# A change to a kernel

A Trainium2 kernel in Tile. Each change is traced through the code before it is run; then its result is given, and at the end why.

## The inputs

From the reference program:

~~~python
D_MODEL = 1024
BATCH = 1
SEQ = 256
DEPTH = 2
N_MIXERS = 2
HEAD_DIM = 64
N_HEADS = D_MODEL // HEAD_DIM
N_RWKV = (DEPTH + 1) // 2
N_MOBA = DEPTH // 2
DECAY_LORA = max(32, int(round(1.8 * D_MODEL ** 0.5 / 32)) * 32)
AAA_LORA = max(32, int(round(1.8 * D_MODEL ** 0.5 / 32)) * 32)
GATE_LORA = max(32, int(round(0.6 * D_MODEL ** 0.8 / 32)) * 32)
GN_EPS = HEAD_DIM * 1e-5
MOBA_BLOCK = 256
MOBA_TOPK = 3
Q_CHUNK = 128
ROPE_THETA = 10000.0
D_FF = -(-8 * D_MODEL // (3 * 256)) * 256
ALPHA = (2 * DEPTH) ** 0.25
BETA = (8 * DEPTH) ** -0.25
LN_EPS = 1e-5
kernel_name = 'rwkv7_moba_deepnorm_hybrid'
_drawn_inputs = setup_inputs
def setup_inputs(seed: int = 0) -> dict:
    key = jax.random.key(seed)
    ks = iter(jax.random.split(key, 32))
    C, H, N, F = D_MODEL, N_HEADS, HEAD_DIM, D_FF
    nrm = lambda shape, s: jax.random.normal(next(ks), shape, jnp.float32) * s
    return {
        'x': nrm((BATCH, SEQ, C), 1.0),
        'rwkv_mu': jax.random.uniform(next(ks), (N_RWKV, 6, C), jnp.float32),
        'rwkv_w_rkv': nrm((N_RWKV, 3, C, C), C ** -0.5),
        'rwkv_w0': jax.random.uniform(next(ks), (N_RWKV, C), jnp.float32, -5.0, 0.5),
        'rwkv_w1': nrm((N_RWKV, C, DECAY_LORA), C ** -0.5),
        'rwkv_w2': nrm((N_RWKV, DECAY_LORA, C), 0.5 * DECAY_LORA ** -0.5),
        'rwkv_a0': nrm((N_RWKV, C), 0.1),
        'rwkv_a1': nrm((N_RWKV, C, AAA_LORA), C ** -0.5),
        'rwkv_a2': nrm((N_RWKV, AAA_LORA, C), 0.5 * AAA_LORA ** -0.5),
        'rwkv_g1': nrm((N_RWKV, C, GATE_LORA), C ** -0.5),
        'rwkv_g2': nrm((N_RWKV, GATE_LORA, C), GATE_LORA ** -0.5),
        'rwkv_k_k': 0.85 + nrm((N_RWKV, C), 0.05),
        'rwkv_k_a': 1.0 + nrm((N_RWKV, C), 0.05),
        'rwkv_r_k': nrm((N_RWKV, H, N), 0.1),
        'rwkv_gn_g': 1.0 + nrm((N_RWKV, C), 0.05),
        'rwkv_gn_b': nrm((N_RWKV, C), 0.02),
        'rwkv_w_o': nrm((N_RWKV, C, C), BETA * C ** -0.5),
        'moba_w_qkv': nrm((N_MOBA, C, 3 * C), C ** -0.5),
        'moba_w_o': nrm((N_MOBA, C, C), BETA * C ** -0.5),
        'ffn_w_in': nrm((DEPTH, C, 2 * F), C ** -0.5),
        'ffn_w_down': nrm((DEPTH, F, C), BETA * F ** -0.5),
        'ln_mix_g': 1.0 + nrm((DEPTH, C), 0.05),
        'ln_mix_b': nrm((DEPTH, C), 0.02),
        'ln_ffn_g': 1.0 + nrm((DEPTH, C), 0.05),
        'ln_ffn_b': nrm((DEPTH, C), 0.02),
    }
def setup_inputs(seed=0):
    import zlib
    import numpy as np
    out = dict(_drawn_inputs(seed))
    spreads = {}
    factors = {'rwkv_w1': 8.0,
     'rwkv_w2': 8.0,
     'rwkv_a0': 6.288,
     'rwkv_k_k': 8.0,
     'rwkv_k_a': 5.326,
     'rwkv_gn_g': 6.049,
     'rwkv_gn_b': 8.0}
    for name, (base, spread) in spreads.items():
        noise = np.random.default_rng([zlib.crc32(name.encode()), seed]).standard_normal(out[name].shape)
        drawn = base * np.exp(spread * noise) if base else spread * noise
        out[name] = __import__('jax').numpy.asarray(drawn.astype(out[name].dtype))
    for name, factor in factors.items():
        out[name] = (out[name] * factor).astype(out[name].dtype)
    return out
~~~

## The kernel

This version passes the check below. Parts that the changes do not touch are left out, as marked.

~~~python
import math
from contextlib import ExitStack
import concourse.bass as bass
import concourse.tile as tile
from concourse import mybir
from concourse._compat import with_exitstack
F32 = mybir.dt.float32
F32R = mybir.dt.float32r
AF = mybir.ActivationFunctionType
ALU = mybir.AluOpType
AX = mybir.AxisListType
PSUM = bass.MemoryType.PSUM
D = 1024
T = 256
H = 16
HD = 64
KT = D // 128
FF = 2816
NJ = FF // 128
C = 64
NC = T // C
ALPHA = 4.0 ** 0.25
LN_EPS = 1e-5
GN_EPS = HD * 1e-5
DEC = math.exp(-0.5)
SCALE = HD ** -0.5
HALF = (slice(0, 64), slice(64, 128))
TOK = (slice(0, 128), slice(128, 256))
W1AT = (1, 2)
NATAT = 3
DUMMY = 0
NSLOT = 24
AZW = "T"
RAW, SPL = 3, 4
FIRST = 2
TAIL = (4, 5)
AHEAD = 0.2
INFLIGHT = 4
TICK, WARM = 10.24 / 3, 3060
MARGIN = 0.85
FILLS = (0, 2, 1, 2, 1, 2, 3, 0)
FILLI = (1, 2, 0, 1)
FREE = 10
LAG = 4
KPS = 1
W2AT = 1
SELAT = 5
SPLITR = True
LATE = 0.93
FENCE = True
GQ = -1
GW = 'back'
HELD = 1
RING = True
WIDE = (slice(0, 512), slice(512, 1024))
NARROW = (slice(0, 512), slice(512, 768), slice(768, 1024))
LAST = ((WIDE, WIDE), (WIDE, NARROW))
OUTS = (1, 1)
OFF = ('ka', 'kk1', 'xxv')
MIXR = 'dve'
MIXA = "dve"
BON = 'pool'
BONW = 'T'
ORDERED = False
PL = {'wo1': [], 'in1': [], 'qkv': [7, 11], 'wo0': [], 'k': [], 'r': [], 'v': [2, 3, 4, 5, 6, 7], 'g2': [0, 1], 'w2': [], 'in0': [5]}
LATER = {'in0': {0: 'x10', 1: 'x10'}, 'qkv': {3: 'n10', 4: 'x21', 5: 'x21', 6: 'x21'}, 'in1': {0: 'n20', 1: 'x30', 2: 'x30', 3: 'x30'}}
LD = {}
MIXV = 'pool'
MIXG = 'pool'
def LEADS(specs):
    res, n = {}, {}
    for i, x in enumerate(specs):
        k = n[x[0]] = n.get(x[0], -1) + 1
        if x[0] in LD:
            a, b, c = LD[x[0]]
            if a <= k < b:
                res[i] = c
    return res
def AFTER(specs):
    res, n = {}, {}
    for i, x in enumerate(specs):
        k = n[x[0]] = n.get(x[0], -1) + 1
        if k in LATER.get(x[0], ()):
            res[i] = LATER[x[0]][k]
    return res
def POOLED(specs):
    res, n = set(), {}
    for i, x in enumerate(specs):
        k = n[x[0]] = n.get(x[0], -1) + 1
        if k in PL.get(x[0], ()):
            res.add(i)
    return res
MU, W0, A0, KK, KA, RK, GNG, GNB = 0, 48, 56, 64, 72, 80, 88, 96
ORDER = mybir.DependencyInfo(mybir.DependencyClass.NoSync, mybir.DependencyReason.DATA)
class Stream:
    def __init__(self, engines, wp, slot, specs, I, gates):
        self.sync, self.act, self.dve, self.pool = engines
        self.pooled, self.hold = POOLED(specs), {}
        self.lead = LEADS(specs)
        self.later, self.ev = AFTER(specs), None
        self.wp, self.slot, self.specs, self.I, self.gates = wp, slot, specs, I, gates
        self.nl = self.nu = 0
        self.raw, self.sp, self.freed, self.done, self.ring = {}, {}, {}, {}, []
        self.split = [Event() for _ in specs]
        self.used = [Event() for _ in range(len(specs) + 1)]
    def load(self, upto):
        while self.nl < len(self.specs) and (self.nl < upto or self.specs[self.nl][1] == "native"):
            i = self.nl
            name, kind, a, b, rows, src = self.specs[i]
            if kind == "native":
                raw = self.slot([1024], f"nat{i}")
            else:
                raw = self.wp.tile([128, 1024], F32, tag="raw", name=f"raw{i}", bufs=RAW)
            v = raw[:rows, :a * b].rearrange("p (a b) -> p a b", a=a)
            if kind != "native":
                self.ring.append(i)
                if len(self.ring) > RAW:
                    self.I.clk.floor = max(self.I.clk.floor, self.freed.get(self.ring[-RAW - 1], 0.0))
            self.sync.dma_start(v, src.rearrange("p (a b) -> p a b", a=a))
            self.raw[i] = v
            self.nl += 1
    def run(self):
        for i, (name, kind, a, b, rows, src) in enumerate(self.specs):
            if i > 0 and self.specs[i - 1][1] == "raw":
                yield self.used[i]
            self.load(i + RAW)
            lead = self.lead.get(i, SPL - 1)
            if i >= lead:
                yield self.used[i - lead]
            r = self.raw.pop(i)
            if kind in ("native", "raw"):
                self.sp[i] = r
                self.I.reach(self.split[i], r)
                continue
            hl = []
            for t in ("hi", "lo")[:1 if kind in ("stack", "cast") else 2]:
                if kind in ("keep", "cast"):
                    x = self.slot([1024], f"{t}{i}", F32R)
                else:
                    x = self.wp.tile([128, 1024], F32R, tag=t, name=f"{t}{i}", bufs=SPL)
                hl.append(x[:rows, :a * b].rearrange("p (a b) -> p a b", a=a))
            if kind in ("split", "stack") and i >= SPL:
                yield self.done[i - SPL]
            if i in self.hold:
                yield self.hold[i]
            if name in self.gates:
                yield self.gates[name]
            yield r
            if kind in ("stack", "cast"):
                (self.pool.tensor_copy if kind == "cast" else self.act.copy)(out=hl[0], in_=r)
                yield hl[0]
                x = slice(rows // 3 * 2, rows)
                if kind == "stack":
                    (self.pool if i in self.pooled else self.dve).tensor_tensor(hl[0][x], r[x], hl[0][x].bitcast(F32), ALU.subtract)
                self.freed[i] = self.I.clk.ready(hl[0])
                self.sp[i] = hl
                self.I.reach(self.split[i], hl[0])
                continue
            n = 2 if name == "wo0" else 1
            c = b // n
            if i in self.later:
# ... lines 162 to 165 left out
            for j in range(n):
                self.act.copy(out=hl[0][:, :, j * c:(j + 1) * c], in_=r[:, :, j * c:(j + 1) * c])
                yield hl[0][:, :, j * c:(j + 1) * c]
                (self.pool if i in self.pooled else self.dve).tensor_tensor(hl[1][:, :, j * c:(j + 1) * c], r[:, :, j * c:(j + 1) * c],
                                       hl[0][:, :, j * c:(j + 1) * c].bitcast(F32), ALU.subtract)
            self.freed[i] = self.I.clk.ready(hl[1])
            self.sp[i] = hl
            self.I.reach(self.split[i], hl[1])
    def low(self, i, r, hl, n):
        yield self.ev(self.later[i])
        yield hl[0]
        c = r.shape[-1] // n
        for j in range(n):
            self.dve.tensor_tensor(hl[1][:, :, j * c:(j + 1) * c], r[:, :, j * c:(j + 1) * c],
                                   hl[0][:, :, j * c:(j + 1) * c].bitcast(F32), ALU.subtract)
        self.freed[i] = self.I.clk.ready(hl[1])
        self.sp[i] = hl
        self.I.reach(self.split[i], hl[1])
    def get(self, name):
        n = self.nu
        assert self.specs[n][0] == name, (self.specs[n][0], name)
        self.nu += 1
        self.I.reach(self.used[n])
        self.done[n - 1] = self.I.clk.free.get("PE", 0.0)
        self.freed.setdefault(n - 1, self.done[n - 1])
        yield self.split[n]
        return self.sp.pop(n)
TABLES = {AF.Sigmoid: ("sigmoid",), AF.Tanh: ("sigmoid", "exp", "silu"), AF.Exp: ("exp",), AF.Sqrt: ("sqrt",),
          AF.Silu: ("silu",)}
class Clock:
    def __init__(self):
        self.free, self.written, self.floor = {"DMA": 0.0, "ACT": 0.6, "POOL": 0.6}, {}, 0.0
        self.queue = 0.584
        self.table, self.ordered = None, ORDERED
        self.columns = {}
    @staticmethod
    def region(x):
        pitch, n = x.ap[0]
        p0, lo = divmod(x.offset, pitch)
        dims = sorted(((st, m) for st, m in x.ap[1:] if m > 1), reverse=True)
        span = [1 + sum((m - 1) * st for st, m in dims[i:]) for i in range(2)]
        period = dims[0][0] if dims and span[1] < dims[0][0] else 0
        return x.name, (p0, p0 + n, lo, lo + span[0], period, lo % period if period else 0, span[1])
    @staticmethod
    def meets(a, b):
        if a[0] >= b[1] or b[0] >= a[1] or a[2] >= b[3] or b[2] >= a[3]:
            return False
        if a[4] and a[4] == b[4]:
            d = (b[5] - a[5]) % a[4]
            return d < a[6] or a[4] - d < b[6]
        return True
    def ready(self, *aps):
        t = 0.0
        for x in aps:
            name, r = self.region(x)
            t = max([t] + [w for q, w in self.written.get(name, ()) if self.meets(q, r)])
        return t
    def write(self, x, t):
        name, r = self.region(x)
        old = [q for q in self.written.get(name, ()) if not (r[0] <= q[0][0] and q[0][1] <= r[1] and r[2] <= q[0][2]
                                                             and q[0][3] <= r[3] and not r[4])]
        self.written[name] = [q for q in old if q[0] != r] + [(r, t)]
    def low(self, t):
        tick = int(t / TICK)
        return self.columns.get(tick, 0.0) < MARGIN * WARM * (t / TICK - tick)
# ... lines 231 to 278 left out
class Engine:
    def __init__(self, tc, eng, name, clk):
        self.tc, self.eng, self.name, self.clk, self.last, self.held = tc, eng, name, clk, None, None
    def __getattr__(self, op):
        f = getattr(self.eng, op)
        def call(*args, **kw):
            ins = f(*args, **kw).ins
            self.clk.charge(self.name, op, args, kw)
            if op != "dma_start":
                held = self.last if self.clk.ordered else self.held
                if held is not None:
                    self.tc.add_manual_dep(ins, held.name, ORDER, reason="order of issue")
                self.last = ins
        return call
    def fence(self):
        if FENCE:
            self.held = self.last
class Event:
    def __init__(self):
        self.t = None
class Issue:
    def __init__(self, clk):
        self.clk, self.now, self.parts, self.n = clk, 0.0, [], 0
    def add(self, rank, gen, thin=False):
        self.parts.append([rank, self.n, 0.0, gen, self.clk.floor, thin])
        self.n += 1
    def reach(self, ev, *aps):
        ev.t = max(self.now, self.clk.ready(*aps))
    def idle(self, eng):
        return lambda: self.clk.free.get(eng, 0.0) - AHEAD
    def after(self, aps, fn, *args, rank=0):
        def part():
            yield aps
            fn(*args)
        self.add(rank, part())
    def when(self, y):
        if isinstance(y, Event):
            return y.t
        if callable(y):
            return y()
        if isinstance(y, (int, float)):
            return y
        return self.clk.ready(*(y if isinstance(y, (tuple, list)) else (y,)))
# ... lines 322 to 334 left out
def weight_specs(a):
    assert FIRST <= LAG <= min(TAIL)
    specs = []
    def s1(name, key, idx, kind="split", cols=128):
        specs.append((name, kind, KT, cols, 128, a[key][idx]))
    def s2(name, key, cb, kind="split"):
        for q in range(4):
            specs.append((name, kind, 2, 512, 128, a[key][cb * 4 + q]))
    def ffn(i):
        for n in range(2 * FIRST):
            specs.append((f"in{i}", "split", 4, 256, 128, a[f"w_if{i}"][n]))
        for j in range(FIRST, NJ):
            for u in range(2):
                s1(f"in{i}", f"w_in{i}", (j - FIRST) * 2 + u)
            if LAG <= j < NJ - TAIL[i] + LAG:
                specs.append((f"down{i}", "split", 1, 1024, 128, a[f"w_dn{i}"][j - LAG]))
        for j in range(NJ - TAIL[i], NJ):
            specs.append((f"down{i}", "keep", 1, 1024, 128, a[f"w_dn{i}"][j]))
# ... lines 353 to 372 left out
    for q in range(4):
        for cb in range(2):
            specs.append(("wo1", "keep" if HELD <= q and not (RING and q >= 2) else "split", 2, 512, 128, a["w_o1"][cb * 4 + q]))
    ffn(1)
    return specs
@with_exitstack
def trunk(ctx, tc, a, out):
# ... lines 380 to 383 left out
    const = ctx.enter_context(tc.tile_pool(name="const", bufs=1))
    wp = ctx.enter_context(tc.tile_pool(name="wp", bufs=2))
    sm = ctx.enter_context(tc.tile_pool(name="sm", bufs=2))
    tp = ctx.enter_context(tc.tile_pool(name="tp", bufs=NSLOT))
    pp = ctx.enter_context(tc.tile_pool(name="pp", bufs=8, space=PSUM))
    l0 = ctx.enter_context(ExitStack())
    early = ctx.enter_context(ExitStack())
    ep = early.enter_context(tc.tile_pool(name="ep", bufs=8))
    uid, pools = [0], {}
    def nm(s):
        uid[0] += 1
        return f"{s}{uid[0]}"
    def bank(name):
        return pp.tile([128, 512], F32, tag="ps", name=nm(name))
    def slot(shape, name, dtype=F32):
        return tp.tile([128] + shape, dtype, tag="t4", name=nm(name))
    def early_slot(shape, name, dtype=F32):
        return ep.tile([128] + shape, dtype, tag="e4", name=nm(name))
    def half_slot(name, dtype=F32):
        return sm.tile([128, 2, T], dtype, tag="w2", name=nm(name), bufs=6)
    I = Issue(clk)
    E = {}
    def ev(name):
        return E.setdefault(name, Event())
    W = Stream((sync, act, dve, pool), wp, slot, weight_specs(a), I, {"wo0": ev(GW), **({"qkv": ev(f"hs0{NJ - 1 - GQ}")} if GQ >= 0 else {})})
    W.ev = ev
    for i in range(2):
        at = [n for n, x in enumerate(W.specs) if x[0] == f"in{i}"][0]
        nxt = [n for n in range(at + 2 * FIRST, len(W.specs)) if W.specs[n][1] == "split"]
        for n in range(4 if i == 0 else 0):
            W.hold[at + n] = ev(f"held2{n}")
        for n in range(2 * FIRST):
            W.hold[nxt[n]] = ev(f"held{i}{n}")
    def mm(ps, lhsT, rhs, start, stop, **kw):
        pe.matmul(ps, lhsT, rhs, start=start, stop=stop, **kw)
    def tr(ps, src):
        pe.transpose(ps, src, ident)
    def table(fn, after):
        t = sm.tile([128, 1], F32, tag="tbl", name=nm("tbl"))
        act.activation(t, after, fn, bias=eps_ln, scale=0.0)
    eps_ln = const.tile([128, 1], F32, name="eps_ln")
    pool.memset(eps_ln, LN_EPS)
    eps_gn = const.tile([128, 1], F32, name="eps_gn")
    pool.memset(eps_gn, GN_EPS)
    table(AF.Sigmoid, eps_ln)
    vec = const.tile([128, 104], F32, name="vec")
# ... lines 430 to 443 left out
    cst = const.tile([128, 514], F32, name="cst")
# ... lines 445 to 448 left out
    ommu = const.tile([128, 48], F32, name="ommu")
    dve.tensor_scalar(ommu, vec[:, 0:48], -1.0, 1.0, ALU.mult, ALU.add)
    omka = const.tile([128, 8], F32, name="omka")
    dve.tensor_scalar(omka, vec[:, KA:KA + 8], -1.0, 1.0, ALU.mult, ALU.add)
    selrk = const.tile([128, KT, 2], F32, name="selrk")
    def pieces(new=slot):
        return [(new([4, T], "xhi", F32R), new([4, T], "xlo", F32R)) for _ in range(2)]
    def wide_pieces():
        return [slot([2, 2, T], "xw", F32R) for _ in range(4)]
    def split(hi, lo, src, done=None, eng=dve):
        yield src
        act.copy(out=hi, in_=src)
        yield hi
        eng.tensor_tensor(lo, src, hi.bitcast(F32), ALU.subtract)
        if done is not None:
            done()
    def count(n, fn):
        left = [n]
        def call():
            left[0] -= 1
            if left[0] == 0:
                fn()
        return call
    def c4(x):
        return x.rearrange("p a (c t) -> p a c t", c=NC)
    def on(name):
        return pool if name in OFF else dve
    def a2(ps):
        return ps.rearrange("p (a t) -> p a t", a=2)
    def mm_s1(ps, w, xs, name=None):
        n = 0
        for k in range(KT):
            if name is not None and k % 2 == 0:
                yield ev(f"{name}{k // 2}")
            xh, xl = xs[k // 4]
            for ww, xx in ((w[0], xh), (w[1], xh), (w[0], xl)):
                mm(ps, ww[:, k, :], xx[:, k % 4, :], start=(n == 0), stop=(n == 3 * KT - 1))
                n += 1
            if k % 4 == 3:
                yield 0.0
    def mm_wide(ps, w, xs):
        for k in range(KT):
            x = xs[k // 2][:, k % 2].rearrange("p a t -> p (a t)")
            mm(ps, w[0][:, k, :], x, start=(k == 0), stop=(k == KT - 1), skip_group_check=True)
            mm(ps[:, :T], w[1][:, k, :], x[:, :T], start=False, stop=(k == KT - 1), skip_group_check=True)
            if k % 4 == 3:
                yield 0.0
    def mm_s2(ps, w, xs, k0, half, first, last):
        n = 0
        for kk in range(2):
            xh, xl = xs[(k0 + kk) // 4]
            k = (k0 + kk) % 4
            for ww, xx in ((w[0], xh), (w[1], xh), (w[0], xl)):
                mm(ps, xx[:, k, TOK[half]], ww[:, kk, :], start=(first and n == 0), stop=(last and n == 5))
                n += 1
    def load_gb(g_, b_):
        res = []
        for src in (g_, b_):
            t = slot([D], "gb")
            act.dma_start(t, bass.AP(tensor=src.tensor, offset=src.offset, ap=[[0, 128], [1, D]]))
            res.append(t)
        return res
    def turn(src, q, name):
        ps = bank(name)
        for k in range(4):
            tr(ps[:, k * 128:(k + 1) * 128], src[:, (q * 4 + k) * 128:(q * 4 + k + 1) * 128])
        return ps.rearrange("p (k t) -> p k t", k=4)
    def layer_norm(hps, x, gb, cuts, done, end=None):
        g, b = gb
        st = sm.tile([128, 3, 6], F32, tag="lnst", name=nm("lnst"))
        for n, sl in enumerate(cuts):
            h = hps[n][:, :sl.stop - sl.start]
            yield h
            dve.scalar_tensor_tensor(x[:, sl], x[:, sl], ALPHA, h, ALU.mult, ALU.add)
            dve.bn_stats(st[:, n, :], x[:, sl])
        mv = sm.tile([128, 2], F32, tag="lnmv", name=nm("lnmv"))
        dve.bn_aggr(mv, st[:, :len(cuts), :])
        rs = sm.tile([128, 1], F32, tag="lnrs", name=nm("lnrs"))
        yield mv
        act.activation(rs, mv[:, 1:2], AF.Sqrt, bias=eps_ln, scale=1.0)
        dve.scalar_tensor_tensor(x[:, :512], x[:, :512], mv[:, 0:1], g[:, :512], ALU.subtract, ALU.mult)
        yield rs
        dve.reciprocal(rs, rs)
        for cb in range(2):
            sl = slice(cb * 512, cb * 512 + 512)
            if cb == 1:
                dve.scalar_tensor_tensor(x[:, sl], x[:, sl], mv[:, 0:1], g[:, sl], ALU.subtract, ALU.mult)
            dve.scalar_tensor_tensor(x[:, sl], x[:, sl], rs, b[:, sl], ALU.mult, ALU.add)
            done(cb)
            if cb == 1 and end is not None:
                dve.fence()
                I.reach(end, x)
            yield 0.0
    def norm_and_turn(ev_in, hps, x, gb, xs, half, done, cuts, end=None, gate=None):
        yield ev_in
        if len(xs) == 4:
            parts = [(x[:, :, 0, TOK[half]], x[:, :, 1, TOK[half]]) for x in xs]
        else:
            parts = [(x[0][:, :, TOK[half]], x[1][:, :, TOK[half]]) for x in xs]
        m = len(parts) // 2
        fin = count(2 * m, lambda: I.reach(done, *(x[1] for x in parts)))
        def turned(q):
            def part():
                if gate is not None:
                    yield gate
                yield x[:, q * 512:(q + 1) * 512]
                v = turn(x, q, "tr")
                for n in range(m):
                    I.add(1, split(*parts[q * m + n], v[:, n * 4 // m:(n + 1) * 4 // m, :], done=fin))
            I.add(1, part())
        yield from layer_norm(hps, x, gb, cuts, turned, end)
    mixed = {}
    xx = [slot([4, T], "xx") for _ in range(2)]
    def shifts():
        for u in range(4):
            q, o = u // 2, (u % 2) * 2
            yield xT[q][:, o:o + 2, :]
            pool.tensor_tensor(xx[q][:, o:o + 2, :], xT[q][:, o:o + 2, 0:T], xT[q][:, o:o + 2, 1:T + 1], ALU.subtract)
    raws = {}
    def mix(rank, name, n, new=None, first=False, eng=dve):
        xs = mixed[name] = pieces(new) if new is not None else [slot([4, T], "mix") for _ in range(2)]
        left = count(4, lambda: I.reach(ev(name), *(p for x in xs for p in (x if new is not None else (x,)))))
        def fin(u):
            I.reach(ev(f"{name}{u}"), *(x[:, (u % 2) * 2:(u % 2) * 2 + 2, :] for x in (xs[u // 2] if new is not None else xs[u // 2:u // 2 + 1])))
            left()
        def part(u):
            q, o = u // 2, (u % 2) * 2
            m = half_slot("mx") if new is not None else xs[q][:, o:o + 2, :]
            mus = [vec[:, MU + n * 8 + u * 2 + k:MU + n * 8 + u * 2 + k + 1] for k in range(2)]
            x0, x1, d = xT[q][:, o:o + 2, 0:T], xT[q][:, o:o + 2, 1:T + 1], xx[q][:, o:o + 2, :]
            yield x1
            if first:
                for k in range(2):
# ... lines 582 to 607 left out
    GC = const.tile([128, KT, NC], F32, name="GC")
# ... lines 609 to 626 left out
    def gate(n, ps):
        hr = sm.tile([128, T], F32R, tag="lr", name=nm("lr"))
        yield ps
        if n == 0:
            src = sm.tile([128, T], F32, tag="lf", name=nm("lf"), bufs=1)
# ... lines 632 to 641 left out
        lst, col, done = ((Ev, W0, "w"), (av, A0, "a"))[n]
        def sigmoid(u, ps):
            for j in range(2):
                p = u * 2 + j
                act.activation(lst[p // 4][:, p % 4, :], ps[:, j * T:(j + 1) * T], AF.Sigmoid,
                               bias=vec[:, col + p:col + p + 1], scale=1.0)
            if u % 2 == 1:
                I.reach(ev(f"{done}{u // 2}"), lst[u // 2])
        yield hr
        yield ev(f"w2{n}")
        hi, lo = (x[:, 0, :] for x in lora2[n])
# ... lines 653 to 676 left out
    AR = [slot([2, NC, 2, C], "AR") for _ in range(4)]
# ... lines 678 to 689 left out
        for hf in range(2):
# ... lines 691 to 694 left out
    rn = const.tile([128, 32], F32, name="rn")
    rnT = const.tile([48, T], F32R, name="rnT")
# ... lines 697 to 707 left out
        for hf in range(2):
# ... lines 709 to 736 left out
    SC = SCh = LD = None
    BKt = [slot([2, 2, NC, C], "BKt") for _ in range(4)]
    KB = [slot([2, NC, 2, C], "KB") for _ in range(4)]
    sb = const.tile([128, 2, 16], F32, name="sb")
# ... lines 741 to 747 left out
        kk = kkr[g][:, o:o + 2, :]
# ... lines 749 to 759 left out
    def receptance(q, ps):
        g, o = q // 2, (q % 2) * 2
        yield ps
        yield ev(f"G{g}")
        r = a2(ps)
        dve.tensor_tensor(AR[q][:, :, :, 1, :], c4(r), G[g][:, o:o + 2, :, 1:C + 1], ALU.mult)
        I.reach(ev(f"ar{q}"), AR[q][:, :, :, 1, :])
        yield ev(f"ka{q}")
        yield I.idle("DVE")
        rk[q] = half_slot("rk")
        dve.tensor_tensor(rk[q], r, kg[g][:, o:o + 2, :], ALU.mult)
        I.reach(ev(f"rk{q}"), rk[q])
    def scores(q):
# ... lines 773 to 776 left out
        left = count(4, lambda: I.reach(ev(f"ld{q}"), LD))
        def done(j, hp, ps):
            for d in range(2):
                r, h = 64 * (1 - hp) + 32 * d, (q * 2 + j) * NC
                act.copy(out=LD[r:r + 32, h:h + NC, :],
                         in_=ps[r:r + 32].rearrange("p (c t) -> p c t", c=NC)[:, :, 32 * d:32 * d + 32])
            left()
            dve.tensor_tensor(SC[:, hp, q * 2 + j], ps.rearrange("p (c t) -> p c t", c=NC),
                              mask[:, None, :].to_broadcast([128, NC, 128]), ALU.mult)
            fin()
# ... lines 787 to 795 left out
    def transposed(q):
        yield ev(f"sc{q}")
        def done(j, ps):
            act.copy(out=BKt[q][:, j].rearrange("p a c t -> p c a t"), in_=ps.rearrange("p (c a t) -> p c a t", c=NC, a=2))
        I.add(6, stacked(q))
        for j in range(2):
            ps = bank("bkt")
            for c in range(NC):
                tr(ps[:, c * 128:(c + 1) * 128], KB[q][:, j, c].rearrange("p o t -> p (o t)"))
            I.after(ps, done, j, ps)
            yield 0.0
    AZ = {}
    def stacked(q):
        yield ev(f"sc{q}")
        yield BKt[q]
        yield ev(AZW)
        AZ[q] = slot([2, 2, NC, C], "AZ")
        for hp in range(2):
            vr, ur = HALF[hp], HALF[1 - hp]
            act.copy(out=AZ[q][vr, :, hp, 1:], in_=SC[vr, hp, q * 2:q * 2 + 2, 1:, 0:64])
            yield AZ[q][vr, :, hp, 1:]
            pool.tensor_copy(out=AZ[q][ur, :, hp, 1:], in_=AR[q][vr, :, 1:, 0, :])
            yield AZ[q][ur, :, hp, 1:]
        I.reach(ev(f"AZ{q}"), AZ[q][:, :, :, 1:])
    def bonus_sums():
        ps = bank("bonus")
        for q in range(4):
            yield ev(f"rk{q}")
            for hf in range(2):
                for j in range(2):
                    p = q * 2 + j
                    mm(ps[:, hf * 16 + p * 2:hf * 16 + p * 2 + 2], rk[q][:, j, TOK[hf]], selrk[:, p, :], True, True)
        yield ps[:, :32]
        act.copy(out=sb, in_=ps[:, :32].rearrange("p (a h) -> p a h", a=2))
        I.reach(ev("sb"), sb)
    def blk(hp, d, d2):
        r = 64 * (1 - hp) + 32 * d
        return SCh[r:r + 32, hp, :, 32 * d2:32 * d2 + 32]
    def inverse():
        LT, TT, TN = slot([32, 32], "LT"), slot([32, 32], "TT"), slot([32, 32], "TN")
        tmp = sm.tile([128, 256], F32, tag="tmp", name="tmp", bufs=1)
# ... lines 837 to 844 left out
        for j in range(31):
            n, m = j + 1, 31 - j
            c = 0 if n <= 8 or not SPLITR else 8 if n <= 16 else 16
            for step in range(2):
                for r0, r1 in ((0, c), (c, n)) if c else ((0, n),):
# ... lines 850 to 860 left out
        for hp in range(2):
            I.reach(ev(f"TN{hp}"), TN)
        yield I.idle("DVE")
        dve.transpose(LD.rearrange("s h t -> s t h"), TT.rearrange("p s t -> p t s"))
        for hp in range(2):
            I.reach(ev(f"back1{hp}"), LD)
        yield I.idle("DVE")
        for d in (1, 0):
            for hp in range(2):
                r = 64 * (1 - hp) + 32 * d
                dve.tensor_copy(out=blk(hp, d, d), in_=LD[r:r + 32])
                yield I.idle("DVE")
        I.reach(ev("back"), SC)
    ready = count(4, lambda: I.reach(ev("T"), SC))
    def merge(hp, TN, nps, tps):
        r = 64 * (1 - hp)
        lo, hi = slice(r, r + 32), slice(r + 32, r + 64)
        parts = [(q, slice(q * 16, q * 16 + 16)) for q in range(2)]
        yield ev(f"TN{hp}")
        for q, hs in parts:
            for i in range(16):
                mm(nps[q][hi, i * 32:(i + 1) * 32], blk(hp, 0, 1)[:, q * 16 + i, :], TN[lo, q * 16 + i, :], True, True)
            I.after(nps[q][hi], lambda q, hs: act.copy(out=TN[hi, hs, :], in_=nps[q][hi].rearrange("p (h s) -> p h s", h=16)), q, hs)
        yield from fill(FILLI[hp])
        yield ev(f"back1{hp}")
        def done(q, hs):
            act.copy(out=blk(hp, 0, 1)[:, hs, :], in_=tps[q][lo].rearrange("p (h s) -> p h s", h=16))
            ready()
        for q, hs in parts:
            yield TN[hi, hs, :]
            for i in range(16):
                mm(tps[q][lo, i * 32:(i + 1) * 32], TN[hi, q * 16 + i, :], LD[hi, q * 16 + i, :], True, True)
            I.after(tps[q][lo], done, q, hs)
        yield from fill(FILLI[2 + hp])
    vt = [slot([D], "v") for _ in range(2)]
    UV = [slot([2, KT, HD], "UV") for _ in range(NC)]
    yt = [slot([H, HD], "y") for _ in range(2)]
    filled = [0]
    def fill(n=1):
        for _ in range(n):
            k = filled[0]
            if k == 16 - FREE:
                return
            filled[0] += 1
            I.reach(ev(f"go{k}"))
            yield ev(f"fill{k}")
    def recurrence():
        S, zs, sp, fins = [None, None], [None, None], [None, None], {}
        group = [(f, i, f * 4 + i, slice(i * 64, (i + 1) * 64)) for f in range(2) for i in range(4)]
        def each(f):
            for i in range(4):
                for hp in range(2):
                    yield i, f * 4 + i, slice(i * 64, (i + 1) * 64), hp, HALF[hp], HALF[1 - hp]
        def z_done(f, z):
            zs[f] = sm.tile([128, 4, HD], F32, tag="zs", name=nm("zs"))
            act.copy(out=zs[f], in_=z[:, :256].rearrange("p (h d) -> p h d", h=4))
            I.reach(ev(f"zs{f}"), zs[f])
        def step_z(f, c):
            if c > 0:
                yield ev(f"AZ{2 * f + 1}")
                yield UV[c][:, :, f * 4:f * 4 + 4, :]
            z = bank("z")
            for i, p, ds, hp, vr, ur in each(f):
                if c == 0:
                    mm(z[ur, ds], SC[vr, hp, p, c, 0:64], UV[c][vr, hp, p, :], True, True)
                else:
                    mm(z[ur, ds], AZ[p // 2][:, p % 2, hp, c, :], UV[c][:, hp, p, :], True, True)
            E[f"zs{f}"] = Event()
            I.after(z[:, :256], z_done, f, z)
        def u_done(f, c, u):
            for hp, cp in ((0, dve.tensor_copy), (1, act.copy)):
                ur = HALF[1 - hp]
                cp(out=UV[c][ur, hp, f * 4:f * 4 + 4, :], in_=u[ur, :256].rearrange("p (h d) -> p h d", h=4))
            I.reach(ev(f"u{f}"), UV[c][:, :, f * 4:f * 4 + 4, :])
        def step_u(f, c):
            yield ev(f"zs{f}")
            u = bank("u")
            for i, p, ds, hp, vr, ur in each(f):
                mm(u[ur, ds], SC[ur, hp, p, c, 0:64], zs[f][ur, i, :], True, True)
            E[f"u{f}"] = Event()
            I.after(u[:, :256], u_done, f, c, u)
        def s_done(f, c, s):
            Sn = sm.tile([128, 4, HD], F32, tag=f"S{f}", name=nm("S"))
# ... lines 944 to 954 left out
        def step_s(f, c):
            yield ev(f"u{f}")
            s = bank("s")
            for i, p, ds, hp, vr, ur in each(f):
                mm(s[vr, ds], BKt[p // 2][:, p % 2, hp, c, :], UV[c][:, hp, p, :], True, True)
            E[f"S{f}"] = Event()
            I.after(s[:, :256], s_done, f, c, s)
        def y_done(f, c, y):
            y3 = yt[c // 2].rearrange("p (h a) d -> p a h d", a=2)
            for hp in range(2):
                act.copy(out=y3[HALF[c % 2], hp, f * 4:f * 4 + 4], in_=y[HALF[hp], :256].rearrange("p (h d) -> p h d", h=4))
            fins[f, c // 2]()
# ... lines 967 to 1004 left out
        for hf in range(2):
# ... lines 1006 to 1029 left out
    def group_norm(hf, f):
        st = sm.tile([128, 8], F32, tag="gst", name=nm("gst"))
        rs = sm.tile([128, 8], F32, tag="grs", name=nm("grs"))
# ... lines 1033 to 1038 left out
        sq = sm.tile([128, 8, HD], F32, tag="w2", name=nm("gsq"), bufs=6)
# ... lines 1040 to 1051 left out
        m = sm.tile([128, 4, 128], F32, tag="w2", name=nm("yg"), bufs=6)
# ... lines 1053 to 1057 left out
    def k_done(u, ps):
        g, o = u // 2, (u % 2) * 2
        tw = [ps[:, j, :] for j in range(2)] if u > 0 else ps
        for j in range(2):
            p = u * 2 + j
            act.activation(kkr[g][:, o + j, :], tw[j], AF.Copy, scale=vec[:, KK + p:KK + p + 1])
        I.reach(ev(f"kk{u}"), kkr[g][:, o:o + 2, :])
        if u < KPS:
            if u > 0:
# ... lines 1067 to 1074 left out
    def v_part(ps, w, hf, q, kks=(0, 1)):
        for kk in kks:
            k = q * 2 + kk
            xh, xl = mixed["xv"][k // 4]
            for n, (ww, xx) in enumerate(((w[0], xh), (w[1], xh), (w[0], xl))):
                mm(ps, xx[:, k % 4, TOK[hf]], ww[:, kk, :], start=(k + n == 0), stop=(k + n == KT + 1))
    def v_done(hf, cb, ps):
        act.copy(out=vt[hf][:, cb * 512:(cb + 1) * 512], in_=ps)
        for c in (2 * hf, 2 * hf + 1):
            for hp in range(2):
                act.copy(out=UV[c][HALF[hp], hp, cb * 4:cb * 4 + 4],
                         in_=ps[HALF[c % 2], :].rearrange("p (h a d) -> p a h d", a=2, d=HD)[:, hp])
        I.reach(ev(f"v{cb}{hf}"), vt[hf][:, cb * 512:(cb + 1) * 512],
                *(x[:, :, cb * 4:cb * 4 + 4] for x in UV[2 * hf:2 * hf + 2]))
    hgs = slot([3, T], "hg", F32R)
    def gates(n, rows, ps):
        yield ps[:rows, :T]
        x = half_slot("sg")[:rows, 0, :]
        act.activation(x, ps[:rows, :T], AF.Sigmoid)
        yield x
        act.copy(out=hgs[:rows, n * 2, :], in_=x)
        yield hgs[:rows, n * 2, :]
        if n == 0:
            dve.tensor_tensor(hgs[:, 1, :], x, hgs[:, 0, :].bitcast(F32), ALU.subtract)
        else:
            dve.tensor_tensor(hgs[32:64, 2, :], x[32:64], hgs[32:64, 2, :].bitcast(F32), ALU.subtract)
        I.reach(ev(f"hg{n}"), hgs[:rows, n:n * 2 + 1, :] if n else hgs[:, 0:2, :])
    def g_done(u, ps):
        act.copy(out=gT[u // 2][:, (u % 2) * 2:(u % 2) * 2 + 2, :], in_=a2(ps))
        if u == 3:
            I.reach(ev("g"), *gT)
    def dense0():
        nonlocal SC, SCh, LD
        yield eps_ln
        ps = bank("warm")
        for _ in range(DUMMY):
            mm(ps, eps_ln.to_broadcast([128, 128]), eps_ln.to_broadcast([128, 512]), True, True)
        for u in range(4):
# ... lines 1113 to 1128 left out
            I.after(ps, k_done, u, ps)
            for at, name, ns in ((W2AT, "w2", (0, 1)), (SELAT, "sel", (2,))):
                if u == at // 2:
                    for n in ns:
                        lora2[n] = yield from W.get(name)
                        I.reach(ev(f"w2{n}"))
        yield ev("xr")
        for q in range(4):
# ... lines 1137 to 1144 left out
        scp = l0.enter_context(tc.tile_pool(name="scp", bufs=1))
        SC = scp.tile([128, 2, KT, NC, 128], F32, name="SC")
        SCh = SC.rearrange("p a h c t -> p a (h c) t")
        LD = scp.tile([128, 32, 32], F32, name="LD")
# ... lines 1149 to 1157 left out
        for hf in range(2):
            I.after(ps[hf], v_done, hf, 0, ps[hf])
        yield ev("xg")
        for n, rows in enumerate((128, 96)):
# ... lines 1162 to 1166 left out
            yield 0.0
        g2 = []
        for n in range(2):
            yield ev(f"hg{n}")
            g2.append((yield from W.get("g2")))
        for u in range(4):
            ps = bank("g")
            for j in range(2):
                p = u * 2 + j
                for n, (ww, xx_) in enumerate(((g2[0][0], hgs[:, 0, :]), (g2[0][1], hgs[:, 0, :]), (g2[0][0], hgs[:, 1, :]),
                                               (g2[1][0], hgs[:96, 2, :]))):
                    mm(ps[:, j * T:(j + 1) * T], ww[:, 0, p * 128:(p + 1) * 128], xx_, start=(n == 0), stop=(n == 3))
                yield 0.0
# ... lines 1180 to 1182 left out
            ws.append((yield from W.get("v")))
        n = 0
        for hf in range(2):
            ps = bank("v")
            for q in range(4):
                for kk in range(2):
                    k = hf * 8 + q * 2 + kk - FREE
                    if k >= 0:
                        yield ev(f"go{k}")
                    v_part(ps, ws[q], hf, q, (kk,))
                    if k >= 0:
                        I.reach(ev(f"fill{k}"))
                    yield 0.0
            I.after(ps, v_done, hf, 1, ps)
        yield ev("xy00")
        xtok = [slot([D], "xtok") for _ in range(2)]
        for hf in range(2):
            act.dma_start(xtok[hf], a["x"][0, TOK[hf], :])
        gb = load_gb(a["ln_mix_g"][0], a["ln_mix_b"][0])
        xn = None
        res = [[None] * 2 for _ in range(2)]
        kept = []
        for hf in range(2):
            res[hf] = [bank("o") for _ in range(2)]
            todo = [(0, q) for q in range(4)] + [(1, q) for q in range(4)]
            if hf == 1:
                todo = [(cb, q) for q0 in (0, 2) for cb in (1, 0) for q in (q0, q0 + 1)]
            for cb, q in todo:
# ... lines 1211 to 1213 left out
                else:
                    w = yield from W.get("wo0")
                    kept.append(w)
                mm_s2(res[hf][cb], w, xs0, q * 2, hf, q == 0, q == 3)
                if (hf, cb) == (1, 1):
                    I.reach(ev(f"held2{q}"))
                if (hf, cb, q) == (1, 0, 2):
                    pe.fence()
                    I.reach(ev("o00"))
                if hf == 1 and (cb, q) == todo[-1]:
                    pe.fence()
                yield 0.0
            if xn is None:
                yield ev("rec")
                l0.close()
                pools["fp"] = ctx.enter_context(tc.tile_pool(name="fp", bufs=2))
                xn = wide_pieces()
            I.add(1, norm_and_turn(ev(f"h0{hf}"), res[hf][::1 - 2 * hf], xtok[hf], gb, xn, hf, ev(f"x1{hf}"), WIDE[::1 - 2 * hf], ev(f"n0{hf}"), ev("gn0") if hf else ev("o00")))
            I.reach(ev(f"h0{hf}"), *res[hf])
        return xn, xtok
    def ffn(i, xs, evs, finish):
        hs, acc = {}, [None] * 2
        fp = pools["fp"]
        def total(ps, tag):
            x = fp.tile([128, T], F32, tag=tag, name=nm(tag))
            yield ps
            act.copy(out=x, in_=ps[:, T:])
            yield x
            dve.tensor_tensor(x, x, ps[:, :T], ALU.add)
            return x
        def hidden(j, ps):
# ... lines 1245 to 1250 left out
            hh, hl = (fp.tile([128, T], F32R, tag=t, name=nm(t), bufs=max(*TAIL, LAG + 1) + 1) for t in ("hh", "hl"))
            yield from split(hh, hl, sg)
            hs[j] = (hh, hl)
            I.reach(ev(f"hs{i}{j}"), hl)
            if j == NJ - 1:
                act.fence()
                dve.fence()
                table(AF.Sqrt, hh.bitcast(F32)[:, 0:1])
        def down(j, w, hf, cuts=None):
            hh, hl = hs[j]
            n = 0
            for ww, xx in ((w[0], hh), (w[1], hh), (w[0], hl)):
                for c, sl in enumerate(LAST[i][hf]):
                    if cuts is None or c in cuts:
                        mm(acc[hf][c][:, :sl.stop - sl.start], xx[:, TOK[hf]], ww[:, 0, sl],
                           start=(j == 0 and n == 0 and sl.start % 512 == 0), stop=(j == NJ - 1 and n == 2),
                           skip_group_check=True)
                n += 1
# ... lines 1269 to 1271 left out
        def hidden_half(hf, ps):
            v = ps.rearrange("p (j u c) -> p u j c", u=2, c=128)
            yield ps
            sg = sm.tile([128, FIRST, 128], F32, tag="w2", name=nm("sg"), bufs=6)
# ... lines 1276 to 1288 left out
        for hf in range(2):
# ... lines 1290 to 1328 left out
        for hf in range(2):
# ... lines 1330 to 1335 left out
    def rope(ps, dst, hf, done):
# ... lines 1337 to 1339 left out
        m = fp.tile([128, 2, 8, HD], F32, tag="ro", name=nm("ro"))
# ... lines 1341 to 1377 left out
    def softmax(h, ps, pts):
        fp = pools["fp"]
        yield ps[:, :384]
        s = fp.tile([128, 384], F32, tag="sc", name=nm("sc"), bufs=4)
        dve.scalar_tensor_tensor(s, ps[:, :384], SCALE, att["causal"], ALU.mult, ALU.add)
        mx = sm.tile([128, 2], F32, tag="nmx", name=nm("nmx"), bufs=4)
        sums = sm.tile([128, 2], F32, tag="sums", name=nm("sums"), bufs=4)
# ... lines 1385 to 1401 left out
        pt = fp.tile([128, 384], F32, tag="pt", name=nm("pt"), bufs=4)
# ... lines 1403 to 1405 left out
    def dense1(xs, xtok):
        fp = pools["fp"]
        cs1 = fp.tile([128, 640], F32, tag="cs1", name="cs1", bufs=1)
# ... lines 1409 to 1412 left out
        gb = load_gb(a["ln_mix_g"][1], a["ln_mix_b"][1])
# ... lines 1414 to 1418 left out
        def va_done(cb, ps, hf):
            act.copy(out=va[hf][:, cb * 512:(cb + 1) * 512], in_=ps)
            if hf == 1:
                I.reach(ev(f"va{cb}"), *(x[:, cb * 512:(cb + 1) * 512] for x in va))
        def qkv_done(cb, ps, hf):
            if cb >= 4:
                I.after(ps, va_done, cb - 4, ps, hf)
            else:
                n = "qk"[cb // 2]
                I.add(1, rope(ps, att[n][cb % 2], hf, ev(f"{n}{hf}{cb % 2}")))
# ... lines 1429 to 1449 left out
        res = [[bank("o") for _ in range(2)] for _ in range(2)]
        ws = {}
        def out_part(hf, q, cb):
            mm_s2(res[hf][cb], ws[q, cb], ats, q * 2, hf, q == 0, q == 3)
# ... lines 1454 to 1461 left out
        xn = wide_pieces()
        for hf in range(2):
# ... lines 1464 to 1473 left out
        xs, xtok = yield from dense0()
        clk.ordered = False
        gb = load_gb(a["ln_ffn_g"][0], a["ln_ffn_b"][0])
        xn = pieces()
        def finish0(hf, ps):
            I.add(1, norm_and_turn(ev(f"f0{hf}"), ps, xtok[hf], gb, xn, hf, ev(f"x2{hf}"), LAST[0][hf], ev(f"n1{hf}")))
            I.reach(ev(f"f0{hf}"), *ps)
        yield from ffn(0, xs, [ev("x10"), ev("x11")], finish0)
        xs = yield from dense1(xn, xtok)
        gb1 = load_gb(a["ln_ffn_g"][1], a["ln_ffn_b"][1])
        def last(hf, ps):
            def store(cb):
                for n in range(OUTS[cb]):
                    c = 512 // OUTS[cb]
                    sl = slice(cb * 512 + n * c, cb * 512 + n * c + c)
                    (sync, act)[n].dma_start(out[0, TOK[hf], sl], xtok[hf][:, sl])
            yield from layer_norm(ps, xtok[hf], gb1, LAST[1][hf], store)
        yield from ffn(1, xs, [ev("x30"), ev("x31")], lambda hf, ps: I.add(1, last(hf, ps)))
    def start():
        mix(0, "xk", 2, early_slot, True)
        yield from shifts()
        I.reach(ev("xx"), *xx)
        mix(2, "xr", 0, early_slot, eng=dict(pool=pool, dve=dve)[MIXR])
        yield ev("xr")
        for p in range(KT):
            pool.tensor_scalar(selrk[:, p, :], sel2, vec[:, RK + p:RK + p + 1], None, ALU.mult)
# ... lines 1500 to 1516 left out
    for hf in range(2):
# ... lines 1518 to 1521 left out
_INS = ['x', 'rwkv_mu', 'rwkv_w_rkv', 'rwkv_w0', 'rwkv_w1', 'rwkv_w2', 'rwkv_a0', 'rwkv_a1', 'rwkv_a2',
# ... lines 1523 to 1544 left out
def _layout(inp):
    import numpy as np
    def s1(w, n=128):
        return w.reshape(KT, 128, w.shape[1] // n, n).transpose(2, 1, 0, 3).reshape(w.shape[1] // n, 128, KT * n)
    def s2(w):
        return w.reshape(4, 2, 128, w.shape[1] // 512, 512).transpose(3, 0, 2, 1, 4).reshape(-1, 128, 1024)
# ... lines 1551 to 1559 left out
    d["w_g1a"], d["w_g1b"] = s1(inp["rwkv_g1"][0][:, :128]), s1(np.tile(inp["rwkv_g1"][0][:, 128:], (1, 3)), 96)
    d["w_g2a"], d["w_g2b"] = inp["rwkv_g2"][0][:128], np.tile(inp["rwkv_g2"][0][128:], (3, 1))
# ... lines 1562 to 1571 left out
def _arrays(inputs):
    import numpy as np
    d = _layout({n: np.asarray(inputs[n]) for n in _INS})
    d.update(_constants())
    return {n: np.ascontiguousarray(v) for n, v in d.items()}
def kernel(**inputs):
# ... lines 1578 to 1581 left out
    for n, v in _arrays(inputs).items():
        arrays[f"in_{n}_dram"] = v
        aps[n] = nc.dram_tensor(f"in_{n}_dram", v.shape, mybir.dt.from_np(v.dtype), kind="ExternalInput").ap()
    o = nc.dram_tensor("out_0_dram", (1, T, D), F32, kind="ExternalOutput").ap()
# ... lines 1586 to 1590 left out
~~~

## The check

Each version is built for the chip and then run in the instruction-level simulator with its race detector on. The run must end, and the outputs must be finite and agree with the reference within bounds. A version can fail by a data race, a semaphore race, a deadlock, NaN or inf, wrong values, a read of memory that it has not written, or a refusal by the build. The simulator fills memory that was never written with NaN and refuses most reads of bytes that still belong to an earlier tile. Tile gives a tile its slot at its first write; tiles of one tag take their slots in the order in which the code first writes them, while other ready work may be reordered; a deadlock over slots is found when the kernel is built.

## Change 1, to the kernel above

~~~diff
--- before.py
+++ after.py
@@ -125,7 +125,7 @@
                 yield self.used[i]
             self.load(i + RAW)
             lead = self.lead.get(i, SPL - 1)
-            if i >= lead:
+            if i >= lead and name != "wo0":
                 yield self.used[i - lead]
             r = self.raw.pop(i)
             if kind in ("native", "raw"):
@@ -139,7 +139,7 @@
                 else:
                     x = self.wp.tile([128, 1024], F32R, tag=t, name=f"{t}{i}", bufs=SPL)
                 hl.append(x[:rows, :a * b].rearrange("p (a b) -> p a b", a=a))
-            if kind in ("split", "stack") and i >= SPL:
+            if kind in ("split", "stack") and i >= SPL and name != "wo0":
                 yield self.done[i - SPL]
             if i in self.hold:
                 yield self.hold[i]
@@ -412,6 +412,8 @@
         nxt = [n for n in range(at + 2 * FIRST, len(W.specs)) if W.specs[n][1] == "split"]
         for n in range(4 if i == 0 else 0):
             W.hold[at + n] = ev(f"held2{n}")
+        for n in range(4 if i == 0 else 0):
+            W.hold[at - 4 + n] = ev(f"vd{n}")
         for n in range(2 * FIRST):
             W.hold[nxt[n]] = ev(f"held{i}{n}")
     def mm(ps, lhsT, rhs, start, stop, **kw):
@@ -1192,6 +1194,8 @@
                     v_part(ps, ws[q], hf, q, (kk,))
                     if k >= 0:
                         I.reach(ev(f"fill{k}"))
+                    if (hf, kk) == (1, 1):
+                        I.reach(ev(f"vd{q}"))
                     yield 0.0
             I.after(ps, v_done, hf, 1, ps)
         yield ev("xy00")
~~~

### Trace

1. Hunks in order.
 - `run`, first: specs named `wo0` no longer yield `self.used[i - lead]`.
 - `run`, second: split `wo0` specs no longer yield `self.done[i - SPL]`.
 - `trunk`: `W.hold[at - 4 + n] = ev(f"vd{n}")` for n = 0..3, on the four specs before the first `in0`.
 - `dense0`: `I.reach(ev(f"vd{q}"))` in the v loop at (hf, kk) = (1, 1).
 
 Memory touched: rings `raw` (3), `hi`/`lo` (4 each), and tag `t4` (24 slots) for kept weights. No shape, bank or semaphore is written by hand.

2. Does dropping `used` leave a key missing? `done[n-1]` is set in `get(n)`, so `done[i-4]` exists only once `used[i-3]` is reached. The second hunk drops that lookup for `wo0` too. No KeyError. The raw ring: `self.load(i + RAW)` reaches raw i+2 in the slot of raw i-1, whose copies were emitted one trip earlier; `wo0` is not in `LATER`. That ring is sound.

3. Which specs get the hold? The `wo0` lines of `weight_specs` are left out. The printed use tells much: hf 0 gets (0,0..3) then (1,0..3), hf 1 reuses all eight through `kept`, starting with cb 1. Eight pairs cannot live in four `hi`/`lo` slots. `held2{q}`, reached at (hf, cb) = (1, 1), gates `in0` 0..3, so cb 1 sits in the ring and cb 0 is best read as "keep": 4 weights × 2 = 8 slots of `t4`.

4. Can `vd{q}` fail to arrive? k = 8 + 2q + kk - 10 in hf 1: q=0 gives -2, -1, no wait; q=1 gives 0, 1; q=3 gives 4, 5. `FILLI` supplies 1+2+0+1 = 4 fills, the recurrence supplies the other two. None of these needs `wo0`. After `vd{q}` the v matmuls on ring slot q are emitted, so `wo0[4+q]` follows its predecessor's readers. The ring order closes, by `v_part(ps, ws[q], hf, q, (kk,))` preceding the reach.

5. What about the kept four, which have no `vd` hold? Their remaining wait is `self.gates["wo0"]`, that is `ev("back")`. Before: `wo0[0..2]` waited on gets of v 5..7, all done together, so six slots were written soon after `back`; `wo0[3]` waited on `used` of `wo0[0]`, which dense0 reaches only after `yield ev("xy00")` and the allocation of `xtok` and `gb`. Now `wo0[3]` follows `wo0[2]` at once: its two `t4` tiles move ahead of the tail of the recurrence.

6. Does `t4` hold this? `stacked` allocates AZ after `yield ev(AZW)`, event `T`, which is reached by `merge` after `back1{hp}`. Tiles of one tag are first written in code order, so the kept weights can come before AZ. Printed tiles live at the start of the recurrence: vt 2, UV 4, AR 4, BKt 4 = 14. Before: 14 + 6 + AZ 4 = 24, exactly `NSLOT`; yt[0] then follows the release of UV[0]. Now: 14 + 8 + 4 = 26. The hidden tiles (gT, any remaining mix pieces) could only add to this.

7. Can releases cover the two extra slots? 14 + 8 + AZ[0], AZ[1] fill 24. Chunk 0 uses SC instead of AZ, so UV[0] can be released after its z, u, s and y reads: AZ[2] gets that slot. AZ[3] needs one more. UV[1] is released only after chunk 1 for both f, and `step_z(1, 1)` starts with `yield ev("AZ3")`. BKt and AR serve later chunks. vt is read by the left-out bonus code. The kept weights are released only after the output matmuls, which need `xy00`, hence the recurrence. The cycle closes: AZ[3] waits on a slot held for the end of the recurrence that needs AZ[3].

8. Could the Issue order put `wo0[3]` after AZ? The copies to `wo0[0..2]` come first and the raw ring must refill, so it is possible; the clock lines are left out. Then `wo0[3]` hi and lo stand ahead of yt[0] and yt[1], or of xs0, and take UV[0] and UV[1]. `y_done` then lacks its slot for yt until later releases, while its y banks stay occupied in the 8-bank `pp` pool. That variant is also short of space, though less certain to lock.

9. Other faults: no new operand and no new engine pair appear, and Tile derives the semaphores. Data stay the same, so neither races nor wrong values follow.

10. Weighing: the ring part is sound, but removing `used` from the kept specs also released `wo0[3]` early into a `t4` pool that was full to the slot. The forecast is a slot deadlock found at the build. The doubt lies in the unseen kinds of `wo0` and the exact place of its fourth copy.

Verdict before the run: it deadlocks (chance of passing: 17 in 100).

### Result

The version deadlocked.

~~~text
DeadlockException: Deadlock detected!
Tile AZ183_1700 (needed by I-1723, InstTensorCopy from kernel.py::285) is waiting for a slot of tag 't4' of pool 'tp' (bufs=24); all of that tag's slots are held by AR19_120, AR20_121, AR21_122, AR22_123, AZ182_1698, BKt23_126, BKt24_127, BKt25_128, BKt26_129, UV33_137, UV34_138, UV35_139, UV36_140, gT39_143, gT40_144, hi31172_1525, hi32175_1538, hi33177_1549, hi34179_1566, lo31173_1526, lo32176_1539, lo33178_1550, lo34180_1567, v32_136.
Tile hi39_2273 (needed by I-2322, InstTensorCopy from kernel.py::285) is waiting for a slot of tag 'hi' of pool 'wp' (bufs=4); all of that tag's slots are held by hi35_1583, hi36_1642, hi37_1686, hi38_1718.
Tile raw42_2323 (needed by I-2324, InstDMACopy from kernel.py::285) is waiting for a slot of tag 'raw' of pool 'wp' (bufs=3); all of that tag's slots are held by raw39_1684, raw40_1716, raw41_1808.
If the tiles on a line above must be live at the same time, raise bufs= for their tag or give some of them another tag.
  line 1590, in kernel: with tile.TileContext(nc) as tc:
~~~

## Why change 1 failed

Another version passed the same check. Against the failing version (the hunks that bear on the fault; 5 others are left out):

~~~diff
--- before.py
+++ after.py
@@ -414,6 +414,7 @@
             W.hold[at + n] = ev(f"held2{n}")
         for n in range(4 if i == 0 else 0):
             W.hold[at - 4 + n] = ev(f"vd{n}")
+            W.hold[at - 8 + n] = ev(f"AZ{n}")
         for n in range(2 * FIRST):
             W.hold[nxt[n]] = ev(f"held{i}{n}")
     def mm(ps, lhsT, rhs, start, stop, **kw):
~~~

The first hunk of the change dropped `yield self.used[i - lead]` for every `wo0` spec, the kept ones included. Before it, `lead` was 3, so the fourth kept spec waited for the `get` of the first, which `dense0` makes only after `yield ev("xy00")`. After it, the four kept pairs needed only `ev("back")`. `stacked` writes its AZ tile after `ev("T")`, which `merge` reaches later.

The message shows the order: hi31 to hi34 and lo31 to lo34 (ids 1525 to 1567) precede AZ182_1698. Holders of `t4`: AR 4, BKt 4, UV 4, gT 2, v32 1, kept 8, AZ182 1, which is 24 of 24. AZ183 is the second AZ tile and finds no slot. The kept pairs are read only by the output matmuls behind the recurrence, which needs the AZ tiles. The lines for hi39 and raw42 are consequences: `wo0` hi35 to hi38 fill the ring unread.

Rule, from the code and message: 24 slots, taken in written order. The added `W.hold[at - 8 + n] = ev(f"AZ{n}")` delays spec 31+n until AZ{n} is written, so at most three pairs can precede AZ3. That is a cure of the order. Which reader still held all four UV tiles is not printed.

On a chip. The build stops while the instructions are being ordered, so no program exists and nothing reaches a chip.

The trace in hindsight. The forecast was right. Steps 5 to 7 decided it: the lost `used` wait, a full `t4`, and a cycle through AZ. Step 6, "Before: 14 + 6 + AZ 4 = 24, exactly `NSLOT`", is false: the message's holders without kept and AZ tiles are 15 (gT 2 held, one v not two), giving 25. Its "14 + 8 + 4 = 26" is 27. Step 7, "14 + 8 + AZ[0], AZ[1] fill 24", is false: 15 + 8 + 1 fill it. "AZ[2] gets that slot" is false: all four UV are held, and the second AZ already waits. "AZ[3] waits on a slot held for the end of the recurrence" names the wrong tile for the same reason: the message's cycle closes at the second AZ tile. The result settles step 3's guess (31 to 34 kept, 35 to 38 ring) and step 8's doubt: kept came first. Step 8's lock over yt is not what the message reports, and the passing version was built without it.

To carry over. When a wait is removed from a weight stream, list which specs lose it by kind, and for kept ones recount the shared tag's slots against the tiles first written later that the weights' readers depend on.
